# A change to a kernel

A Trainium2 kernel in Tile for eight cores. Each change is traced through the code before it is run; then its result is given, and at the end why.

## The inputs

From the reference program:

~~~python
D_MODEL = 1024
BATCH = 1
SEQ = 512
DEPTH = 2
SSM_WIDTH = D_MODEL // 2
SSM_GROUP = 16
SSM_GROUPS = SSM_WIDTH // SSM_GROUP
SSM_STATE = 64
SSM_DT_MIN = 1e-3
SSM_DT_MAX = 1e-1
RET_HEADS = 4
RET_QK_DIM = D_MODEL // 16
RET_V_DIM = 2 * RET_QK_DIM
RET_QK_WIDTH = RET_HEADS * RET_QK_DIM
RET_V_WIDTH = RET_HEADS * RET_V_DIM
RET_CHUNK = 128
RET_THETA = 10000.0
ATT_HEADS = 8
ATT_HEAD_DIM = 64
ATT_WIDTH = ATT_HEADS * ATT_HEAD_DIM
MOBA_BLOCK = 256
MOBA_TOPK = 3
ATT_Q_CHUNK = 128
ROPE_THETA = 500000.0
ROPE_DIM = ATT_HEAD_DIM // 4
N_BRANCH = 3
FFN_HIDDEN = 2816
CONV_WIDTH = 3
NORM_EPS = 1e-6
NEG_INF = -1e30
IN_SPLITS = [SSM_WIDTH, RET_QK_WIDTH, RET_QK_WIDTH, RET_V_WIDTH, RET_V_WIDTH,
             ATT_WIDTH, ATT_WIDTH, ATT_WIDTH, N_BRANCH * D_MODEL]
N_IN = sum(IN_SPLITS)
kernel_name = "hybrid_s5_retention_moba_convffn"
~~~

The reference program's inputs, by name, type and shape, before any split over the cores:

~~~text
x: bfloat16 [1, 512, 1024]
norm1_g: bfloat16 [2, 1024]
w_in: bfloat16 [2, 1024, 6656]
ssm_lambda_re: bfloat16 [2, 32, 64]
ssm_lambda_im: bfloat16 [2, 32, 64]
ssm_log_dt: bfloat16 [2, 32]
ssm_b_re: bfloat16 [2, 32, 64, 16]
ssm_b_im: bfloat16 [2, 32, 64, 16]
ssm_c_re: bfloat16 [2, 32, 16, 64]
ssm_c_im: bfloat16 [2, 32, 16, 64]
ssm_d: bfloat16 [2, 512]
ssm_w_glu: bfloat16 [2, 512, 512]
ret_gn_g: bfloat16 [2, 512]
attn_qn_g: bfloat16 [2, 64]
attn_kn_g: bfloat16 [2, 64]
w_br_ssm: bfloat16 [2, 512, 1024]
w_br_ret: bfloat16 [2, 512, 1024]
w_br_att: bfloat16 [2, 512, 1024]
w_o: bfloat16 [2, 1024, 1024]
norm2_g: bfloat16 [2, 1024]
ffn_w_up: bfloat16 [2, 1024, 5632]
ffn_conv_w: bfloat16 [2, 3, 5632]
ffn_conv_b: bfloat16 [2, 5632]
ffn_w_down: bfloat16 [2, 2816, 1024]
~~~

## The kernel

This version passes the check below. Parts that the changes do not touch are left out, as marked.

~~~python
import contextlib
import math
import numpy as np
import ml_dtypes
import concourse.bass as bass
import concourse.tile as tile
from concourse import mybir
F32 = mybir.dt.float32
F16 = mybir.dt.float16
BF16 = mybir.dt.bfloat16
ALU = mybir.AluOpType
ACTF = mybir.ActivationFunctionType
AXX = mybir.AxisListType.X
D = 1024
L = 512
NL = 2
EPS = 1e-6
NCHUNK = 2
T = L // NCHUNK
TH = T // 2
NT = T // 128
CS = 8
NH = TH // CS
NN = T // CS
FT = [(0, 128), (128, 128), (256, 96)]
MAGIC = 1.5 * 2.0 ** 23
TAGS = {"E": "B", "O": "C", "F": "D", "G": "A"}
STAG = {"junk": "q1", "r1": "q1", "r2": "q2", "BSP": "fng", "fnr2": "fnr", "fkr2": "fkr"}
TWO = {"p", "pts", "pr", "dgp", "mx", "sm", "vm", "rsq", "fth", "fgb", "fa1"}
# ... lines 30 to 98 left out
def kernel(tc, ins, outs):
    nc = tc.nc
    pid = nc.partition_id()
    Kernel(tc, nc, ins, outs, pid).run()
def weave(*gens):
    gens = list(gens)
    while gens:
        for g in list(gens):
            try:
                next(g)
            except StopIteration:
                gens.remove(g)
class Kernel:
    def __init__(self, tc, nc, ins, outs, pid):
        self.tc, self.nc, self.ins, self.outs, self.pid = tc, nc, ins, outs, pid
# ... lines 114 to 126 left out
    def mm(self, ch, shape=(128, 512), dt=F32):
        return self.pmm.tile(list(shape), dt, name=f"mm{ch}", tag=f"mm{ch}")
    def sc(self, shape=(128, 512), dt=F32):
        return self.psc.tile(list(shape), dt, name="sc", tag="sc")
    def st(self, ch, shape=(128, 512), dt=F32):
        return self.pst.tile(list(shape), dt, name=f"st{ch}", tag=f"st{ch}")
    def tmp(self, tag, shape, dt=F32):
        return self.tp.tile(list(shape), dt, name=tag, tag=tag, bufs=1 if tag in ("rb0", "rb1") else (2 if tag in TWO else NCHUNK))
    def stmp(self, tag, shape, dt=F32):
        return self.sup.tile(list(shape), dt, name=tag, tag=STAG.get(tag, tag))
    def act(self, out, in_, func, **kw):
        return self.nc.scalar.activation(out, in_, func, **kw)
    def stt(self, out, in0, scalar, in1, op0, op1):
        return self.nc.vector.scalar_tensor_tensor(out, in0, scalar, in1, op0, op1)
    def tt(self, out, a, b, op, eng=None):
        return (eng or self.nc.vector).tensor_tensor(out, a, b, op)
    def ts(self, out, a, s1, s2, op0, op1=None, eng=None):
        if op1 is None:
            return (eng or self.nc.vector).tensor_scalar(out, a, s1, None, op0)
        return (eng or self.nc.vector).tensor_scalar(out, a, s1, s2, op0, op1)
    def body(self):
        nc, cp = self.nc, self.cp
        f16, b16, f32, decay = _tables()
        df16 = nc.inline_tensor(f16, name="cf16")
        self.df16 = df16
        db16 = nc.inline_tensor(b16, name="cb16")
        df32 = nc.inline_tensor(f32, name="cf32")
        ddec = nc.inline_tensor(decay, name="cdec")
        n16 = f16.shape[1]
        self.x0tok = []
        for ch in range(NCHUNK):
            self.x0tok.append(self.ap.tile([128, NT, D], BF16, name=f"x0tok{ch}", tag=f"evB{ch}"))
        self.cb = cp.tile([128, 256], BF16, name="cb")
        nc.scalar.dma_start(out=self.cb[:], in_=db16[:, :])
        self.c16 = cp.tile([128, n16], F16, name="c16")
        nc.scalar.dma_start(out=self.c16[:, 1024:n16], in_=df16[:, 1024:n16])
        self.load_x0(0)
        self.c32 = cp.tile([128, f32.shape[1]], F32, name="c32")
        self.x0own = cp.tile([128, 4, 128], BF16, name="x0own")
        self.decay = cp.tile([128, L], F32, name="decay")
        c = self.c16
        self.COS, self.SIN = c[:, 0:512], c[:, 512:1024]
        self.PERM, self.ID16 = c[:, 1024:1152], c[:, 1152:1280]
        self.SWAP, self.NSWAP, self.ID2 = c[:, 1280:1408], c[:, 1408:1536], c[:, 1536:1664]
        self.IDB, self.MASK = self.cb[:, 0:128], self.cb[:, 128:256]
        self.ID32 = self.c32[:, 0:128]
        m = self.c32[:, 128:224]
        self.KIDX, self.NIDX, self.GM = m[:, 0:9], m[:, 9:25], m[:, 73:77]
        self.SGN, self.GQK = m[:, 77:78], m[:, 78:80]
        self.IDD = self.c32[:, 224:288]
        self.ones = cp.tile([128, 1], BF16, name="ones")
        nc.vector.memset(self.ones[:], 1.0)
        self.nhalf = cp.tile([128, 8], F32, name="nhalf")
        nc.vector.memset(self.nhalf[:], -0.5)
        wp = self.wp
        self.GP = wp.tile([128, 9, 320], F16, name="GP")
        self.BSP = wp.tile([128, 576], F16, name="BSP")
        self.KB = wp.tile([128, 8, 128], F16, name="KB")
        self.GLU = wp.tile([128, 8, 128], BF16, name="glu")
        self.W = [dict() for _ in range(NL)]
        self.S = {}
        self.load_small()
        nc.scalar.dma_start(out=self.c32[:], in_=df32[:, :])
        self.load_proj(0, lambda: self.load_x0(1))
        nc.sync.dma_start(out=self.decay[:], in_=ddec[bass.ds(self.pid, 1)].rearrange("o p f -> (o p) f"))
        nc.sync.dma_start(
            out=self.x0own[:],
            in_=self.ins["x"][0].rearrange("(a p) d -> p a d", p=128)[:, :, bass.ds(self.pid * 128, 128)],
        )
        self.load_glu(0)
        self.load_mid(0)
        self.load_ffn(0)
        self.prep_vec()
        self.prep_x0(0)
        self.norm0(0)
        self.prep_x0(1)
        self.norm0(1)
        self.prep_vec2()
        self.prep_tab()
        self.prep_small(0)
        weave(self.proj_qkv(0, 0))
        self.prep_ssm(0)
        self.retgate(0, 0)
        weave(self.attention(0, 0), self.gates(0, 0), self.ssm(0, 0))
        weave(self.retention(0, 0), self.proj_qkv(0, 1))
        self.prep_res()
        self.glu(0, 0)
        self.retgate(0, 1)
        weave(self.ssm(0, 1), self.attention(0, 1))
        self.merge(0, 0)
        self.load_proj(1)
        weave(self.retention(0, 1), self.gates(0, 1))
        self.wo(0, 0)
        self.glu(0, 1)
        self.prep_conv(0)
        self.merge(0, 1)
        self.load_glu(1)
        self.load_mid(1)
        self.load_ffn(1)
        self.norm(0, 0, "D")
        self.wo(0, 1)
        self.ffn(0, 0)
        self.norm(0, 1, "D")
        self.prep_ssm(1)
        self.prep_small(1)
        self.reduce(0, 0)
        self.norm(1, 0, "F")
        self.ffn(0, 1)
        self.reduce(0, 1)
        self.phase1(1, 0)
        self.norm(1, 1, "F")
        self.glu(1, 0)
        weave(self.ssm(1, 1), self.proj_qkv(1, 1))
        self.merge(1, 0)
        self.retgate(1, 1)
        self.wo(1, 0)
        weave(self.attention(1, 1), self.gates(1, 1))
        weave(self.retention(1, 1))
        self.norm(1, 0, "D")
        self.prep_conv(1)
        self.glu(1, 1)
        self.merge(1, 1)
        self.wo(1, 1)
        self.ffn(1, 0)
        self.norm(1, 1, "D")
        self.reduce(1, 0)
        self.ffn(1, 1)
        self.reduce(1, 1)
    def phase1(self, l, ch):
        weave(self.ssm(l, ch), self.proj_qkv(l, ch))
        self.retgate(l, ch)
        weave(self.attention(l, ch), self.gates(l, ch))
        weave(self.retention(l, ch))
    def mid(self, l, ch):
        self.glu(l, ch)
        self.merge(l, ch)
        self.wo(l, ch)
    def load_x0(self, ch):
        for a in range(NT):
            r = (ch * NT + a) * 128
            eng = self.nc.scalar if a == 1 and ch == 0 else self.nc.sync
            eng.dma_start(out=self.x0tok[ch][:, a, :], in_=self.ins["x"][0][r : r + 128, :])
    def load_proj(self, l, after=None):
        nc, pid = self.nc, self.pid
        w = self.W[l]
        src = self.ins["w_in"][l].rearrange("(k p) c -> p k c", p=128)
        def seg(name, width, parts, eng=nc.sync):
            t = self.wp.tile([128, 8, width], BF16, name=f"{name}{l}", tag=name)
            for o, off, n in parts:
                eng.dma_start(out=t[:, :, o : o + n], in_=src[:, :, bass.ds(off, n)])
            w[name] = t
        hp = pid * 64
        hh = (pid // 2) * 64
        other = (pid // 2) * 256 + 64 - pid * 64
        seg("wq", 128, [(0, hp + 2048, 64), (64, hh + 512, 64)])
        seg("wk", 128, [(0, hp + 2560, 64), (64, hh + 768, 64)])
        seg("wv", 192, [(0, hp + 3072, 64), (64, hp + 1024, 64), (128, other + 1024, 64)])
        if after is not None:
            after()
            nc.sync.dma_start(out=self.c16[:, 0:1024], in_=self.df16[:, 0:1024])
        seg("wu", 64, [(0, hp, 64)])
        seg("wgr", 64, [(0, hp + 1536, 64)])
        seg("wgt", 384, [(b * 128, pid * 128 + 3584 + b * 1024, 128) for b in range(3)])
    def load_small(self):
        nc, pid, ins = self.nc, self.pid, self.ins
        wp = self.wp
        g, e = nc.gpsimd, nc.scalar
        pg = wp.tile([12, 128], BF16, name="pg")
        g.dma_start(out=pg[0:8, :], in_=ins["norm1_g"][0].rearrange("(k p) -> k p", p=128))
        pl = wp.tile([24, 128], BF16, name="pl")
        for i, nm in enumerate(("ssm_lambda_re", "ssm_lambda_im")):
            e.dma_start(out=pl[i * 8 : i * 8 + 8, 0:64], in_=ins[nm].rearrange("l g p -> (l g) p"))
        ldt = wp.tile([128, 2, 4], BF16, name="ldt")
        g.dma_start(out=ldt[:], in_=ins["ssm_log_dt"][:, :].partition_broadcast(128))
        for i, nm in enumerate(("ssm_d", "ret_gn_g", "attn_qn_g", "attn_kn_g")):
            g.dma_start(out=pl[16 + 2 * i : 18 + 2 * i, 0:64], in_=ins[nm][:, :])
        ba1 = wp.tile([128, 8, 16], BF16, name="ba1")
        ba2 = wp.tile([128, 8, 16], BF16, name="ba2")
        bre = ins["ssm_b_re"].rearrange("l g p h -> p (l g) h")
        bim = ins["ssm_b_im"].rearrange("l g p h -> p (l g) h")
        g.dma_start(out=ba1[0:64], in_=bre)
        g.dma_start(out=ba1[64:128], in_=bim)
        g.dma_start(out=ba2[0:64], in_=bim)
        g.dma_start(out=ba2[64:128], in_=bre)
        cn = wp.tile([64, 2, 2, 64], BF16, name="cn")
        g.dma_start(out=cn[:, :, 0, :], in_=ins["ssm_c_re"].rearrange("l g h p -> (g h) l p"))
        g.dma_start(out=cn[:, :, 1, :], in_=ins["ssm_c_im"].rearrange("l g h p -> (g h) l p"))
        g.dma_start(out=pg[8:10, :], in_=ins["norm2_g"][:, bass.ds(pid * 128, 128)])
        g.dma_start(out=pg[10:12, :], in_=ins["norm1_g"][:, bass.ds(pid * 128, 128)])
        g.memset(self.GP[:], 0.0)
        g.memset(self.BSP[:], 0.0)
        g.memset(self.KB[:], 0.0)
        g.memset(self.GLU[:], 0.0)
        cw = wp.tile([4, 2, 2, 352], BF16, name="cw")
        for h in range(2):
            sl = bass.ds(pid * 352 + h * 2816, 352)
            g.dma_start(out=cw[0:3, :, h, :], in_=ins["ffn_conv_w"].rearrange("l j c -> j l c")[:, :, sl])
            g.dma_start(out=cw[3:4, :, h, :], in_=ins["ffn_conv_b"][:, :].unsqueeze(0)[:, :, sl])
        self.P = dict(pg=pg, pl=pl, ldt=ldt, cn=cn, ba1=ba1, ba2=ba2, cw=cw)
    def load_glu(self, l):
        nc, ins, glu = self.nc, self.ins, self.GLU
        gsrc = ins["ssm_w_glu"][l].rearrange("(r p) c -> p r c", p=64)
        nc.sync.dma_start(out=glu[0:64, :, 0:64], in_=gsrc)
        nc.sync.dma_start(out=glu[64:128, :, 64:128], in_=gsrc)
    def load_mid(self, l):
        nc, pid, ins, wp = self.nc, self.pid, self.ins, self.wp
        w = self.W[l]
        wra = wp.tile([128, 8, 128], BF16, name=f"wra{l}", tag="wra")
        nc.sync.dma_start(out=wra[0:64], in_=ins["w_br_ret"][l].rearrange("(r p) c -> p r c", p=64))
        nc.sync.dma_start(out=wra[64:128], in_=ins["w_br_att"][l].rearrange("(r p) c -> p r c", p=64))
        ws = wp.tile([128, 8, 128], BF16, name=f"ws{l}", tag="ws")
        ssrc = ins["w_br_ssm"][l].rearrange("(r p) c -> p r c", p=64)
        nc.sync.dma_start(out=ws[0:64], in_=ssrc)
        nc.sync.dma_start(out=ws[64:128], in_=ssrc)
        wo = wp.tile([128, 8, 128], BF16, name=f"wo{l}", tag="wo")
        nc.sync.dma_start(out=wo[:], in_=ins["w_o"][l].rearrange("(r p) c -> p r c", p=128))
        w.update(glu=self.GLU, wra=wra, ws=ws, wo=wo)
    def load_ffn(self, l):
        nc, pid, ins, wp = self.nc, self.pid, self.ins, self.wp
        w = self.W[l]
        src = ins["ffn_w_up"][l].rearrange("(k p) c -> p k c", p=128)
        up = wp.tile([128, 8, 704], BF16, name=f"up{l}", tag="up")
        for h in range(2):
            for k in range(0, 8, 4):
                nc.sync.dma_start(
                    out=up[:, k : k + 4, h * 352 : h * 352 + 352],
                    in_=src[:, k : k + 4, bass.ds(pid * 352 + h * 2816, 352)],
                )
        dn = wp.tile([128, 3, 1024], BF16, name=f"dn{l}", tag="dn")
        for i, (o, n) in enumerate(FT):
            nc.sync.dma_start(out=dn[0:n, i, :], in_=ins["ffn_w_down"][l][o : o + n, :])
        w.update(up=up, dn=dn)
    def prep_vec(self):
        nc, wp = self.nc, self.wp
        ps = self.st(0, (128, 12), BF16)
        nc.tensor.transpose(ps[:, 0:8], self.P["pg"][0:8], self.IDB[0:8, 0:8])
        pg = wp.tile([128, 8], F32, name="pgc")
        nc.vector.tensor_copy(pg[:], ps[:, 0:8])
        self.pg = pg
    def prep_vec2(self):
        nc, wp, P = self.nc, self.wp, self.P
        pl = P["pl"]
        nc.vector.tensor_copy(pl[:, 64:128], pl[:, 0:64])
        ps = self.st(1, (128, 40), BF16)
        nc.tensor.transpose(ps[:, 0:24], pl[:], self.IDB[0:24, 0:24])
        nc.tensor.transpose(ps[:, 24:36], P["pg"][:], self.IDB[0:12, 0:12])
        pc = wp.tile([128, 36], F32, name="pc")
        nc.vector.tensor_copy(pc[:], ps[:, 0:36])
        self.pc = pc
        for l in range(NL):
            w = self.W[l]
            w["g2"] = pc[:, 32 + l : 33 + l]
            w["g1n"] = pc[:, 35:36]
            w["dcol"], w["gn"] = pc[:, 16 + l : 17 + l], pc[:, 18 + l : 19 + l]
    def prep_small(self, l):
        nc, wp = self.nc, self.wp
        w, pc = self.W[l], self.pc
        gq = wp.tile([128, 2], F32, name=f"gq{l}")
        nc.vector.tensor_copy(gq[:], self.GQK)
        self.tt(gq[0:64, 0:1], pc[0:64, 20 + l : 21 + l], self.GQK[0:64, 0:1], ALU.mult)
        self.tt(gq[0:64, 1:2], pc[0:64, 22 + l : 23 + l], self.GQK[0:64, 1:2], ALU.mult)
        for src, tn in ((self.COS, "rtc"), (self.SIN, "rts")):
            t = wp.tile([128, 2, L], F16, name=f"{tn}{l}", tag=tn)
            for i in range(2):
                self.ts(t[:, i, :], src, gq[:, i : i + 1], None, ALU.mult)
            w[tn] = t
    def prep_conv(self, l):
        nc, wp = self.nc, self.wp
        w = self.W[l]
        pcw = self.st(1, (128, 6, 4), BF16)
        cwc = wp.tile([128, 6, 4], F32, name=f"cwc{l}")
        for h in range(2):
            for i, (o, n) in enumerate(FT):
                nc.tensor.transpose(pcw[0:n, i * 2 + h, :], self.P["cw"][:, l, h, o : o + n], self.IDB[0:4, 0:4])
        nc.vector.tensor_copy(cwc[:, 0:4, :], pcw[:, 0:4, :])
        nc.vector.tensor_copy(cwc[0:96, 4:6, :], pcw[0:96, 4:6, :])
        w["cwc"] = cwc
        hb = wp.tile([128, 3], F32, name=f"hb{l}")
        for i, (o, n) in enumerate(FT):
            self.ts(hb[0:n, i : i + 1], cwc[0:n, 2 * i, 3:4], 0.5, None, ALU.mult)
        w["hb"] = hb
        dg = wp.tile([128, 6, 3, 128], F16, name=f"dg{l}", tag="dg")
        for i, (o, n) in enumerate(FT):
            for h in range(2):
                for j in range(3):
                    self.ts(dg[0:n, i * 2 + h, j, 0:n], self.ID16[0:n, 0:n], cwc[0:n, i * 2 + h, j : j + 1], None, ALU.mult)
        w["dg"] = dg
    def prep_x0(self, ch):
        nc = self.nc
        if ch == 0:
            self.ss0 = self.cp.tile([128, 4], F32, name="ss0")
            self.x0T = []
            self.xres = []
        junk = self.stmp("junk", (128, D), BF16)
        xt = self.x0tok[ch]
        for a in range(NT):
            self.act(junk[:], xt[:, a, :], ACTF.Square, accum_out=self.ss0[:, ch * NT + a : ch * NT + a + 1])
        o = self.ap.tile([128, 8, T], F16, name=f"x0T{ch}", tag=f"evD{ch}")
        for k in range(0, 8, 2):
            ps = self.mm(ch, (128, 2, NT, 128), BF16)
            for q in range(2):
                for a in range(NT):
                    nc.tensor.transpose(ps[:, q, a, :], xt[:, a, (k + q) * 128 : (k + q + 1) * 128], self.IDB)
            for q in range(2):
                g = self.pg[:, k + q : k + q + 1]
                src = ps[:, q].rearrange("p a t -> p (a t)")
                if ch:
                    self.act(o[:, k + q, :], src, ACTF.Copy, scale=g)
                else:
                    self.ts(o[:, k + q, :], src, g, None, ALU.mult)
        self.x0T.append(o)
    def prep_res(self):
        nc = self.nc
        for ch in range(NCHUNK):
            ps = self.mm(ch, (128, NT, 128), BF16)
            for a in range(NT):
                nc.tensor.transpose(ps[:, a, :], self.x0own[:, ch * NT + a, :], self.IDB)
            t = self.ap.tile([128, T], F32, name=f"xres0_{ch}", tag=f"xF{ch}")
            self.act(t[:], ps[:].rearrange("p a t -> p (a t)"), ACTF.Copy)
            self.xres.append(t)
    def frac_sincos(self, turns, shape, s_out, c_out, pre, eng):
        r = self.stmp(pre + "r", shape)
        self.ts(r[:], turns, MAGIC, MAGIC, ALU.add, ALU.subtract, eng=eng)
        f = self.stmp(pre + "f", shape)
        self.tt(f[:], turns, r[:], ALU.subtract, eng=eng)
        g = self.stmp(pre + "g", shape)
        self.ts(g[:], f[:], 0.25, None, ALU.add, eng=eng)
        r2 = self.stmp(pre + "r2", shape)
        self.ts(r2[:], g[:], MAGIC, MAGIC, ALU.add, ALU.subtract, eng=eng)
        self.tt(g[:], g[:], r2[:], ALU.subtract, eng=eng)
        tp = 2.0 * math.pi * (1.0 - 1e-7)
        self.act(s_out, f[:], ACTF.Sin, scale=tp)
        self.act(c_out, g[:], ACTF.Sin, scale=tp)
    def prep_tab(self):
        nc, wp, P = self.nc, self.wp, self.P
        tt, ts, stmp = self.tt, self.ts, self.stmp
        pool = nc.gpsimd
        lam = self.pc
        lre, lim = lam[:, 0:8], lam[:, 8:16]
        dt = stmp("dt", (128, 8))
        self.act(dt[:], P["ldt"][:].rearrange("p l g -> p (l g)"), ACTF.Exp)
        ar = stmp("ar", (128, 8))
        tt(ar[:], lre, dt[:], ALU.mult)
        th = stmp("th", (128, 8))
        self.stt(th[:], lim, 1.0 / (2.0 * math.pi), dt[:], ALU.mult, ALU.mult)
        rr = stmp("thr", (128, 8))
        ts(rr[:], th[:], MAGIC, MAGIC, ALU.add, ALU.subtract)
        tt(th[:], th[:], rr[:], ALU.subtract)
        th8 = stmp("th8", (128, 8))
        ts(th8[:], th[:], 8.0, None, ALU.mult)
        rr8 = stmp("thr8", (128, 8))
        ts(rr8[:], th8[:], MAGIC, MAGIC, ALU.add, ALU.subtract)
        tt(th8[:], th8[:], rr8[:], ALU.subtract)
        bk = [128, 9, 8]
        kx = self.KIDX.unsqueeze(2).to_broadcast(bk)
        mag = stmp("mag", bk)
        tt(mag[:], ar[:].unsqueeze(1).to_broadcast(bk), kx, ALU.mult)
        self.act(mag[:], mag[:], ACTF.Exp)
        b25 = [128, 25, 8]
        ang = stmp("ang", b25)
        tt(ang[:, 0:9], th[:].unsqueeze(1).to_broadcast(bk), kx, ALU.mult)
        b16 = [128, 16, 8]
        tt(ang[:, 9:25], th8[:].unsqueeze(1).to_broadcast(b16), self.NIDX.unsqueeze(2).to_broadcast(b16), ALU.mult)
        sk, ck = stmp("sk", b25), stmp("ck", b25)
        self.frac_sincos(ang[:], b25, sk[:], ck[:], "fk", nc.vector)
        bn = [128, 8, 64]
        ts(sk[:, 9:25], sk[:, 9:25], self.SGN, None, ALU.mult, eng=pool)
        COSN = wp.tile(bn, F32, name="COSN")
        SINN = wp.tile(bn, F32, name="SINN")
        bo = [128, 8, 8, 8]
        def lo(t):
            return t[:, 9:17].rearrange("p n g -> p g n").unsqueeze(2).to_broadcast(bo)
        def hi(t):
            return t[:, 17:25].rearrange("p n g -> p g n").unsqueeze(3).to_broadcast(bo)
        def v4(t):
            return t[:].rearrange("p g (a b) -> p g a b", b=8)
        p1 = stmp("fnf", bn)
        tt(v4(p1), lo(ck), hi(ck), ALU.mult, eng=pool)
        p2 = stmp("fng", bn)
        tt(v4(p2), lo(sk), hi(sk), ALU.mult, eng=pool)
        tt(COSN[:], p1[:], p2[:], ALU.subtract, eng=pool)
        p3 = stmp("fnf", bn)
        tt(v4(p3), lo(ck), hi(sk), ALU.mult, eng=pool)
        p4 = stmp("fng", bn)
        tt(v4(p4), lo(sk), hi(ck), ALU.mult, eng=pool)
        tt(SINN[:], p3[:], p4[:], ALU.add, eng=pool)
        RHO = wp.tile(bn, F32, name="RHO")
        rho = wp.tile([128, 8], F32, name="rho")
        nc.vector.tensor_copy(rho[:], mag[:, 8, :])
        pool.tensor_copy(RHO[:], rho[:].unsqueeze(2).to_broadcast(bn))
        for ch in range(NCHUNK):
            pool.memset(RHO[:, :, ch * NN], 0.0)
        lr, li = wp.tile(bk, F32, name="lr"), wp.tile(bk, F32, name="li")
# ... lines 520 to 526 left out
        nr = stmp("nr", (128, 8))
        ts(nr[:], lr[:, 1, :], 1.0, None, ALU.subtract)
        wr, wi = wp.tile([128, 8], F32, name="wr"), wp.tile([128, 8], F32, name="wi")
        a, b = stmp("wa", (128, 8)), stmp("wb", (128, 8))
# ... lines 531 to 538 left out
        tt(wi[:], a2[:], den[:], ALU.mult)
        ts(P["ba2"][0:64], P["ba2"][0:64], -1.0, None, ALU.mult)
        cn4 = wp.tile([64, 2, 2, 2, 64], BF16, name="cn4")
        cn = P["cn"]
        nc.vector.tensor_copy(cn4[:, :, 0, 0, :], cn[:, :, 0, :])
        ts(cn4[:, :, 0, 1, :], cn[:, :, 1, :], -1.0, None, ALU.mult)
        ts(cn4[:, :, 1, 0, :], cn[:, :, 1, :], -1.0, None, ALU.mult)
        ts(cn4[:, :, 1, 1, :], cn[:, :, 0, :], -1.0, None, ALU.mult)
        for l in range(NL):
            g = slice(4 * l, 4 * l + 4)
            self.W[l].update(
                COSN=COSN[:, g, :], SINN=SINN[:, g, :], RHO=RHO[:, g, :], rho=rho[:, g],
# ... lines 551 to 553 left out
    def prep_ssm(self, l):
        nc, wp = self.nc, self.wp
        w = self.W[l]
        tt, ts, stmp = self.tt, self.ts, self.stmp
        pool = nc.gpsimd
        lr, li = w["lr"], w["li"]
        GP, BSP, KB = self.GP, self.BSP, self.KB
        bs = [128, 4, 16]
        wrb, wib = w["wr"].unsqueeze(2).to_broadcast(bs), w["wi"].unsqueeze(2).to_broadcast(bs)
        BS, BS2 = stmp("BS", bs), stmp("BS2", bs)
        t1, t2 = stmp("bt1", bs), stmp("bt2", bs)
        tt(t1[:], w["ba1"], wrb, ALU.mult)
        tt(t2[:], w["ba2"], wib, ALU.mult)
        tt(BS[:], t1[:], t2[:], ALU.add)
        t3, t4 = stmp("bt3", bs), stmp("bt4", bs)
        tt(t3[:], w["ba2"], wrb, ALU.mult)
        tt(t4[:], w["ba1"], wib, ALU.mult)
        tt(BS2[:], t3[:], t4[:], ALU.subtract)
        b4 = [128, 8, 4, 16]
        q1, q2 = stmp("q1", b4), stmp("q2", b4)
        tt(q1[:], BS[:].unsqueeze(1).to_broadcast(b4), lr[:, 0:8, :].unsqueeze(3).to_broadcast(b4), ALU.mult)
        tt(q2[:], BS2[:].unsqueeze(1).to_broadcast(b4), li[:, 0:8, :].unsqueeze(3).to_broadcast(b4), ALU.mult)
        WS = stmp("WS", (128, 8, 2, 64), F16)
        f1, f2 = q1[:].rearrange("p k g h -> p k (g h)"), q2[:].rearrange("p k g h -> p k (g h)")
        tt(WS[:, :, 0, :], f1, f2, ALU.add)
        self.act(WS[:, :, 1, :], WS[:, :, 0, :], ACTF.Copy)
        psw = self.st(1, (128, 8, 128), F16)
        for k in range(8):
            nc.tensor.transpose(psw[:, k, :], WS[:, k].rearrange("p d c -> p (d c)"), self.ID16)
        wsf = stmp("wsf", (128, 8, 128), F16)
        self.act(wsf[:], psw[:], ACTF.Copy)
        WT = wp.tile([128, 4, 8, 128], F16, name=f"WT{l}", tag="WT")
        for g in range(4):
            ts(WT[:, g], wsf[:], self.GM[:, g : g + 1], None, ALU.mult)
        w["WT"] = WT
        psn = self.st(1, (128, 128), BF16)
        for i in range(2):
            nc.tensor.transpose(psn[:, i * 64 : i * 64 + 64], w["cn4"][:, i].rearrange("q a p -> q (a p)"), self.IDB[0:64, 0:64])
        ca = stmp("ca", (128, 2, 4, 16))
        nc.vector.tensor_copy(ca[:].rearrange("p a g h -> p (a g h)"), psn[:])
        c4 = [128, 9, 4, 16]
        r1, r2 = stmp("r1", c4), stmp("r2", c4)
        tt(r1[:], ca[:, 0].unsqueeze(1).to_broadcast(c4), lr.unsqueeze(3).to_broadcast(c4), ALU.mult)
        tt(r2[:], ca[:, 1].unsqueeze(1).to_broadcast(c4), li.unsqueeze(3).to_broadcast(c4), ALU.mult)
        tt(GP[:].rearrange("p k (g c) -> p k g c", c=80)[:, :, :, 0:16], r1[:], r2[:], ALU.add)
        bv = BSP[:].rearrange("p (g c) -> p g c", c=144)
        for d in range(2):
            nc.vector.tensor_copy(bv[:, :, d * 64 : d * 64 + 16], BS[:])
        psk = self.st(1, (128, 8, 64))
        for g in range(4):
            nc.tensor.matmul(
                psk[:], BSP[:, g * 128 : g * 128 + 128], GP[:, 0:8, g * 64 : g * 64 + 64], start=(g == 0), stop=(g == 3)
            )
        k0 = stmp("k0", (128, 64))
        self.stt(k0[:], self.IDD, w["dcol"], psk[:, 0, :], ALU.mult, ALU.add)
        for h in range(2):
            r = slice(h * 64, h * 64 + 64)
            nc.vector.tensor_copy(KB[r, 0, r], k0[r, :])
            self.act(KB[r, 1:8, r], psk[r, 1:8, :], ACTF.Copy)
        w.update(GP=GP, KB=KB)
    def rsqrt(self, out, ssq, scale, n):
# ... lines 615 to 618 left out
        m, y, a = m[:, 0:n], y[:, 0:n], a[:, 0:n]
        self.ts(m, ssq, scale, EPS, ALU.mult, ALU.add)
        self.ts(a.bitcast(I32), m.bitcast(I32), 1, None, ALU.logical_shift_right)
        self.ts(y.bitcast(I32), a.bitcast(I32), -1.0, float(0x5F3759DF), ALU.mult, ALU.add)
        for it in range(2):
            self.stt(a, y, -0.5, y, ALU.mult, ALU.mult)
            self.tt(a, a, m, ALU.mult)
            self.stt(out if it == 1 else y, a, 1.5, y, ALU.add, ALU.mult)
    def bcast_rows(self, ps, col, rows, n=NT):
        for i in range(n):
            self.nc.tensor.matmul(
                ps[0:rows, i * 128 : i * 128 + 128],
                col[:, i : i + 1].to_broadcast([128, rows]),
                self.ID16,
                start=True,
                stop=True,
            )
    def norm_apply(self, ch, rcol, src):
        nc = self.nc
        ps = self.st(ch, (128, T))
        self.bcast_rows(ps, rcol, 128)
        rb = self.tmp(f"rb{ch}", (128, T), F16)
        self.act(rb[:], ps[:], ACTF.Copy)
        xn = self.ap.tile([128, 8, T], F16, name=f"xn{ch}", tag=f"xn{ch}")
        for k in range(0, 8, 2):
            self.tt(xn[:, k : k + 2, :], src(k), rb[:].unsqueeze(1).to_broadcast([128, 2, T]), ALU.mult)
        self.xn = getattr(self, "xn", {})
        self.xn[ch] = xn
    def norm0(self, ch):
        rc = self.tmp(f"rc{ch}", (128, NT), F16)
        self.rsqrt(rc[:], self.ss0[:, ch * NT : (ch + 1) * NT], 1.0 / D, NT)
        self.norm_apply(ch, rc, lambda k: self.x0T[ch][:, k : k + 2, :])
    def norm(self, l, ch, which):
        al = self.S[which, ch]
        st = self.tmp(f"nst{ch}", (128, NT))
        self.nc.vector.tensor_reduce(
            st[:], al[:, :, T : T + 2 * NT].bitcast(F32).rearrange("p r t -> p t r"), AXX, ALU.add
        )
        rc = self.tmp(f"rc{ch}", (128, NT), F16)
        self.rsqrt(rc[:], st[:], 1.0 / D, NT)
        self.norm_apply(ch, rc, lambda k: al[:, k : k + 2, 0:T])
    def exchange(self, key, ch, msg, shape, pattern, dt=F16, mode="repeat", raw=False):
        tc = self.tc
        after = getattr(self, "last", None)
        every = self.ap.tile(shape, dt, name=f"ev{key}{ch}", tag=f"ev{TAGS.get(key, key)}{ch}")
        with tc.collective(replica_groups=ALL8, shared_outs=[every[:]], sems=1, stream=f"s{ch}") as cc:
            (recv,) = cc.sems
            dst, src = every[:], msg
            if raw:
                dst, src = dst.bitcast(mybir.dt.uint16), src.bitcast(mybir.dt.uint16)
            with tc.issue_after(after) if after else contextlib.nullcontext():
                inc = cc.remote_dma_broadcast_einops(dst, src, remote_sem=recv, **{mode: pattern})
            self.last = [
                i for i in self.nc.cur_bb.bb.instructions
                if isinstance(i, mybir.InstRemoteDMABroadcastHostgenTriggerAnt)
            ][-1]
            cc.wait_inc(recv, inc, acquire=[every[:]])
        self.S[key, ch] = every
        return every
    def proj_u(self, l, ch):
        nc, w, xn = self.nc, self.W[l], self.xn[ch]
        ps = self.st(ch, (128, TH))
        for h in range(2):
            for k in range(8):
                nc.tensor.matmul(
                    ps[h * 64 : h * 64 + 64, :], w["wu"][:, k, :], xn[:, k, h * TH : (h + 1) * TH],
                    start=(k == 0), stop=(k == 7),
                )
        u = self.ap.tile([128, TH], F16, name=f"u{ch}", tag=f"u{ch}")
        self.act(u[:], ps[:], ACTF.Copy)
        self.S["u", ch] = u
    def ssm(self, l, ch):
        nc, w = self.nc, self.W[l]
        self.proj_u(l, ch)
        yield
        u = self.S["u", ch]
        nsl = slice(ch * NN, (ch + 1) * NN)
# ... lines 696 to 703 left out
        for h in range(2):
# ... lines 705 to 707 left out
            self.tt(sb[:, :, o], bp[h][:], w["SINN"][:, :, n], ALU.mult)
        yield
        zp = self.st(ch, (128, 4, NN))
        nc.tensor.matmul(zp[:], self.ID16, cb[:], start=True, stop=False)
        nc.tensor.matmul(zp[:], self.SWAP, sb[:], start=False, stop=True)
        z = self.ap.tile([128, 4, NN], F32, name=f"z{ch}", tag=f"z{ch}")
# ... lines 714 to 735 left out
        self.tt(sz[:], z[:], w["SINN"][:, :, nsl], ALU.mult)
        yield
        sp = self.st(ch, (128, 4, NN))
        nc.tensor.matmul(sp[:], self.ID16, cz[:], start=True, stop=False)
        nc.tensor.matmul(sp[:], self.NSWAP, sz[:], start=False, stop=True)
        Sp = self.ap.tile([128, 4, NN + 1], F16, name=f"Sp{ch}", tag=f"Sp{ch}")
# ... lines 742 to 746 left out
        self.S["Sp", ch] = Sp
        yield
        y = self.st(ch, (128, NH, 8))
        uv = u[:].rearrange("p (n j) -> p n j", j=8)
# ... lines 751 to 767 left out
        inner = self.tmp("inner", (128, TH))
        self.ts(inner[:], x2[:], 2.0 * c1 * 0.044715, 2.0 * c1, ALU.mult, ALU.add)
        self.tt(inner[:], inner[:], xh[:], ALU.mult)
        th = self.tmp("x2", (128, TH))
        self.act(th[:], inner[:], ACTF.Tanh)
        yg = self.ap.tile([128, TH], F16, name=f"yg{ch}", tag=f"yg{ch}")
        self.stt(yg[:], th[:], 1.0, xh[:], ALU.add, ALU.mult)
        self.S["yg", ch] = yg
        self.exchange("A", ch, yg[:], [128, 8, TH], "R p f -> S p R f")
    def proj_qkv(self, l, ch):
        nc, w, xn = self.nc, self.W[l], self.xn[ch]
        S = self.S
        ps = self.mm(ch, (128, 2, T))
        for i, nm in enumerate(("q", "k")):
            for k in range(8):
                nc.tensor.matmul(ps[:, i, :], w["w" + nm][:, k, :], xn[:, k, :], start=(k == 0), stop=(k == 7))
        sq = self.tmp("sqqk", (64, 2, T), BF16)
        self.act(sq[:], ps[0:64], ACTF.Square)
        raw = self.tmp("rawqk", (128, 2, T), F16)
        self.act(raw[:], ps[:], ACTF.Copy)
        yield
        ssq = self.st(ch, (128, 2, NT))
        for i in range(2):
            for a in range(NT):
                nc.tensor.matmul(ssq[:, i, a : a + 1], sq[:, i, a * 128 : a * 128 + 128], self.ones[0:64, :], start=True, stop=True)
        rq = self.tmp("rq", (128, 2, NT), F16)
        self.rsqrt(rq[:].rearrange("p a t -> p (a t)"), ssq[:].rearrange("p a t -> p (a t)"), 1.0 / 64, 2 * NT)
        tsl = slice(ch * T, (ch + 1) * T)
        cc = self.tmp("rcqk", (128, 2, T), F16)
        ss = self.tmp("rsqk", (128, 2, T), F16)
        self.tt(cc[:], raw[:], w["rtc"][:, :, tsl], ALU.mult)
        self.tt(ss[:], raw[:], w["rts"][:, :, tsl], ALU.mult)
        v = self.ap.tile([128, NT, 192], F16, name=f"v{ch}", tag=f"v{ch}")
        ps = self.mm(ch, (128, NT, 192))
        for a in range(NT):
            for k in range(8):
                nc.tensor.matmul(ps[:, a, :], xn[:, k, a * 128 : a * 128 + 128], w["wv"][:, k, :], start=(k == 0), stop=(k == 7))
        nm = self.tmp("vm", (128, NT))
        nc.vector.tensor_reduce(nm[:], ps[:, :, 64:192], AXX, ALU.add, negate=True)
        self.ts(nm[:], nm[:], 1.0 / 128, None, ALU.mult)
        self.act(v[:, :, 0:64], ps[:, :, 0:64], ACTF.Copy)
        self.tt(v[:, :, 64:192], ps[:, :, 64:192], nm[:].unsqueeze(2).to_broadcast([128, NT, 128]), ALU.add)
        S["v", ch] = v
        yield
        po = self.mm(ch, (128, 2, T))
        nc.tensor.matmul(po[:], self.ID16, cc[:], start=True, stop=False)
        nc.tensor.matmul(po[:], self.PERM, ss[:], start=False, stop=True)
        pb = self.st(ch, (64, 2 * T))
        self.bcast_rows(pb, rq[:].rearrange("p a t -> p (a t)"), 64, 2 * NT)
        rb = self.tmp("rbq", (64, 2, T), F16)
        self.act(rb[:].rearrange("p a t -> p (a t)"), pb[:], ACTF.Copy)
        o = self.ap.tile([128, 2, T], F16, name=f"qk{ch}", tag=f"qk{ch}")
        self.tt(o[0:64], po[0:64], rb[:], ALU.mult)
        self.act(o[64:128], po[64:128], ACTF.Copy)
        S["qT", ch], S["kT", ch] = o[:, 0, :], o[:, 1, :]
        S["b1", ch] = self.ap.tile([128, T], F16, name=f"b1{ch}", tag=f"b1{ch}")
    def attention(self, l, ch):
        nc, S = self.nc, self.S
        yp = self.mm(ch, (128, T))
        for i in range(NT):
            gi = ch * NT + i
            nk = gi + 1
            sp = self.sc((128, nk, 128))
            for c2 in range(ch + 1):
                n = NT if c2 < ch else i + 1
                last = c2 == ch
                nc.tensor.matmul(
                    sp[:, c2 * NT : c2 * NT + n, :].rearrange("p a t -> p (a t)"),
                    S["qT", ch][0:64, i * 128 : i * 128 + 128],
                    S["kT", c2][0:64, 0 : n * 128],
                    start=(c2 == 0), stop=False, skip_group_check=True,
                )
            nc.tensor.matmul(sp[:, gi, :], self.IDB, self.MASK, start=False, stop=True, skip_group_check=True)
            spf = sp[:].rearrange("p a t -> p (a t)")
            yield
            mx = self.tmp("mx", (128, 1))
            nc.vector.tensor_reduce(mx[:], spf, AXX, ALU.max, negate=True)
            p = self.tmp("p", (128, 4, 128), F16)
            sm = self.tmp("sm", (128, 1))
            self.act(p[:, 0:nk, :].rearrange("p a t -> p (a t)"), spf, ACTF.Exp, bias=mx[:], accum_out=sm[:])
            nc.vector.reciprocal(sm[:], sm[:])
            dg = self.tmp("dgp", (128, 128), F16)
            self.ts(dg[:], self.ID2, sm[:], None, ALU.mult)
            yield
            pt = self.sc((128, 4, 128))
            for m in range(nk):
                nc.tensor.matmul(pt[:, m, :], p[:, m, :], dg[:], start=True, stop=True)
            pts = self.tmp("pts", (128, 4, 128), F16)
            if i % 2:
                self.act(pts[:, 0:nk, :], pt[:, 0:nk, :], ACTF.Copy)
            else:
                nc.vector.tensor_copy(pts[:, 0:nk, :], pt[:, 0:nk, :])
            for m in range(nk):
                nc.tensor.matmul(
                    yp[64:128, i * 128 : i * 128 + 128], S["v", m // NT][:, m % NT, 0:64], pts[:, m, :],
                    start=(m == 0), stop=(m == nk - 1),
                )
        self.act(S["b1", ch][64:128, :], yp[64:128, :], ACTF.Copy)
    def retgate(self, l, ch):
        nc, w, xn = self.nc, self.W[l], self.xn[ch]
        ps = self.mm(ch, (64, T))
        for k in range(8):
            nc.tensor.matmul(ps[:], w["wgr"][:, k, :], xn[:, k, :], start=(k == 0), stop=(k == 7))
        th = self.tmp("grt", (64, T), F16)
        self.act(th[:], ps[:], ACTF.Tanh, scale=0.5)
        gs = self.tmp("gs", (64, T), F16)
        self.stt(gs[:], th[:], 1.0, ps[:], ALU.add, ALU.mult)
        self.S["gs", ch] = gs
    def retention(self, l, ch):
        nc, S, w = self.nc, self.S, self.W[l]
        gs = S["gs", ch]
        op = self.mm(ch, (128, T))
        nkt = (ch + 1) * NT
        for m in range(nkt):
            off = max(0, m - ch * NT) * 128
            n = T - off
            sp = self.sc((128, n))
            nc.tensor.matmul(
                sp[:], S["kT", m // NT][64:128, (m % NT) * 128 : (m % NT) * 128 + 128], S["qT", ch][64:128, off:T],
                start=True, stop=True,
            )
            yield
            d0 = ch * T + off - m * 128
            pr = self.tmp("pr", (128, T), F16)
            self.tt(pr[:, 0:n], sp[:], self.decay[:, d0 : d0 + n], ALU.mult)
            nc.tensor.matmul(
                op[:, off:T], S["v", m // NT][:, m % NT, 64:192], pr[:, 0:n],
                start=(m == 0), stop=(m == nkt - 1), skip_group_check=True,
            )
        yield
        sq = self.tmp("osq", (128, T), BF16)
        self.act(sq[:], op[:], ACTF.Square)
        ssq = self.st(ch, (128, NT))
        for a in range(NT):
            nc.tensor.matmul(ssq[:, a : a + 1], sq[:, a * 128 : a * 128 + 128], self.ones[:], start=True, stop=True)
        t1 = self.tmp("ret1", (64, T))
        self.stt(t1[:], op[0:64, :], w["gn"][0:64, :], gs[:], ALU.mult, ALU.mult)
        rc = self.tmp("orc", (128, NT), F16)
        self.rsqrt(rc[:], ssq[:], 1.0 / 128, NT)
        pb = self.st(ch, (64, T))
        self.bcast_rows(pb, rc, 64)
        self.tt(S["b1", ch][0:64, :], pb[:], t1[:], ALU.mult)
        self.exchange("B", ch, S["b1", ch][:], [128, 8, T], "R p f -> S p R f")
    def gates(self, l, ch):
        nc, w, xn = self.nc, self.W[l], self.xn[ch]
        tg = self.ap.tile([128, 3, T], F16, name=f"tg{ch}", tag=f"tg{ch}")
        for b0, n in ((1, 2), (0, 1)):
            ps = self.mm(ch, (128, n, T))
            for b in range(n):
                for k in range(8):
                    c = (b0 + b) * 128
                    nc.tensor.matmul(ps[:, b, :], w["wgt"][:, k, c : c + 128], xn[:, k, :], start=(k == 0), stop=(k == 7))
                yield
            self.act(tg[:, b0 : b0 + n, :], ps[:], ACTF.Tanh, scale=0.5)
        self.S["tg", ch] = tg
    def glu(self, l, ch):
        nc, w, S = self.nc, self.W[l], self.S
        ps = self.st(ch, (128, TH))
        for r in range(8):
            nc.tensor.matmul(ps[:], w["glu"][:, r, :], S["A", ch][:, r, :], start=(r == 0), stop=(r == 7))
        th = self.tmp("glt", (128, TH), F16)
        self.act(th[:], ps[:], ACTF.Tanh, scale=0.5)
        ys = self.ap.tile([128, TH], F16, name=f"ys{ch}", tag=f"ys{ch}")
        self.stt(ys[:], th[:], 1.0, S["yg", ch][:], ALU.add, ALU.mult)
        self.exchange("G", ch, ys[:], [128, 8, TH], "R p f -> S p R f")
    def merge(self, l, ch):
        nc, w, S = self.nc, self.W[l], self.S
        tg = S["tg", ch]
        ms = []
        zr, za = self.mm(ch, (128, T)), self.mm(ch, (128, T))
        for r in range(8):
            nc.tensor.matmul(zr[:], w["wra"][0:64, r, :], S["B", ch][0:64, r, :], start=(r == 0), stop=(r == 7))
            nc.tensor.matmul(za[:], w["wra"][64:128, r, :], S["B", ch][64:128, r, :], start=(r == 0), stop=(r == 7))
        for b, z in ((1, zr), (2, za)):
            m = self.tmp(f"mg{b}", (128, T), F16)
            self.stt(m[:], tg[:, b, :], 1.0, z[:], ALU.add, ALU.mult)
            ms.append(m)
        s1 = self.tmp("mgs", (128, T), F16)
        self.tt(s1[:], ms[0][:], ms[1][:], ALU.add)
        zs = [self.mm(ch, (128, TH)), self.mm(ch, (128, TH))]
        for r in range(8):
            for h in range(2):
                p = slice(h * 64, h * 64 + 64)
                nc.tensor.matmul(zs[h][:], w["ws"][p, r, :], S["G", ch][p, r, :], start=(r == 0), stop=(r == 7))
        m0 = self.tmp("mg0", (128, T), F16)
        for h in range(2):
            o = slice(h * TH, (h + 1) * TH)
            self.stt(m0[:, o], tg[:, 0, o], 1.0, zs[h][:], ALU.add, ALU.mult)
        mo = self.ap.tile([128, T], F16, name=f"mo{ch}", tag=f"mo{ch}")
        self.tt(mo[:], s1[:], m0[:], ALU.add)
        self.exchange("C", ch, mo[:], [128, 8, T], "R p f -> S p R f")
    def residual_out(self, ch, ps, scale, g, key):
        nc = self.nc
        xr = self.xres[ch]
        xo = self.ap.tile([128, T], F32, name=f"x{key}{ch}", tag=f"x{key}{ch}")
        self.stt(xo[:], ps, scale, xr[:], ALU.mult, ALU.add)
        self.xres[ch] = xo
        if g is None:
            return
        msg = self.ap.tile([128, T + 2 * NT], F16, name=f"m{key}{ch}", tag=f"m{key}{ch}")
        sq = self.tmp("xsq", (128, T), BF16)
        self.act(sq[:], xo[:], ACTF.Square)
        self.ts(msg[:, 0:T], xo[:], g, None, ALU.mult)
        ssq = self.st(ch, (128, NT))
        for a in range(NT):
            nc.tensor.matmul(ssq[:, a : a + 1], sq[:, a * 128 : a * 128 + 128], self.ones[:], start=True, stop=True)
        nc.vector.tensor_copy(msg[:, T : T + 2 * NT].bitcast(F32), ssq[:])
        self.exchange(key, ch, msg[:], [128, 8, T + 2 * NT], "R p f -> S p R f", raw=True)
    def wo(self, l, ch):
        nc, w, S = self.nc, self.W[l], self.S
        ps = self.mm(ch, (128, T))
        for r in range(8):
            nc.tensor.matmul(ps[:], w["wo"][:, r, :], S["C", ch][:, r, :], start=(r == 0), stop=(r == 7))
        self.residual_out(ch, ps[:], 0.25, w["g2"], "D")
    def ffn(self, l, ch):
        nc, w, S, xn = self.nc, self.W[l], self.S, self.xn[ch]
        hr = self.ap.tile([128, 6, T + 2], F16, name=f"hr{ch}", tag=f"hr{ch}")
        if ch == 0:
            nc.gpsimd.memset(hr[:, :, 0:2], 0.0)
        else:
            pv = S["hr", ch - 1]
            nc.vector.tensor_copy(hr[:, 0:4, 0:2], pv[:, 0:4, T : T + 2])
            nc.vector.tensor_copy(hr[0:96, 4:6, 0:2], pv[0:96, 4:6, T : T + 2])
        S["hr", ch] = hr
        a = self.ap.tile([128, 3, T], F16, name=f"fa{ch}", tag=f"fa{ch}")
        for i, (o, n) in enumerate(FT):
            ps = self.mm(ch, (128, 2, T))
            for h in range(2):
                for k in range(8):
                    nc.tensor.matmul(
                        ps[0:n, h, :], w["up"][:, k, h * 352 + o : h * 352 + o + n], xn[:, k, :],
                        start=(k == 0), stop=(k == 7),
                    )
            nc.vector.tensor_copy(hr[0:n, 2 * i, 2 : T + 2], ps[0:n, 0, :])
            self.act(hr[0:n, 2 * i + 1, 2 : T + 2], ps[0:n, 1, :], ACTF.Copy)
            cp = self.st(ch, (128, 2, T))
            for h in range(2):
                for t in range(3):
                    nc.tensor.matmul(
                        cp[0:n, h, :], w["dg"][0:n, 2 * i + h, t, 0:n], hr[0:n, 2 * i + h, t : t + T],
                        start=(t == 0), stop=(t == 2),
                    )
            th = self.tmp("fth", (128, T), F16)
            self.act(th[0:n, :], cp[0:n, 0, :], ACTF.Tanh, scale=0.5, bias=w["hb"][0:n, i : i + 1])
            gb = self.tmp("fgb", (128, T), F16)
            self.act(gb[0:n, :], cp[0:n, 0, :], ACTF.Identity, scale=0.5, bias=w["hb"][0:n, i : i + 1])
            a1 = self.tmp("fa1", (128, T), F16)
            self.stt(a1[0:n, :], th[0:n, :], 1.0, gb[0:n, :], ALU.add, ALU.mult)
            self.stt(a[0:n, i, :], cp[0:n, 1, :], w["cwc"][0:n, 2 * i + 1, 3:4], a1[0:n, :], ALU.add, ALU.mult)
        me = self.ap.tile([128, 8, T], F16, name=f"me{ch}", tag=f"xn{ch}")
        for c in range(0, 8, 2):
            ps = self.mm(ch, (128, 2, T))
            for q in range(2):
                for i, (o, n) in enumerate(FT):
                    nc.tensor.matmul(
                        ps[:, q, :], w["dn"][0:n, i, (c + q) * 128 : (c + q) * 128 + 128], a[0:n, i, :],
                        start=(i == 0), stop=(i == 2),
                    )
            if (c // 2) % 2:
                nc.vector.tensor_copy(me[:, c : c + 2, :], ps[:])
            else:
                self.act(me[:, c : c + 2, :], ps[:], ACTF.Copy)
        self.exchange("E", ch, me[:], [128, 8, T], "R p S f -> S p R f", mode="rearrange")
    def reduce(self, l, ch):
        nc, w, S = self.nc, self.W[l], self.S
        ps = self.mm(ch, (128, T))
        for r in range(8):
            nc.tensor.matmul(ps[:], self.ID16, S["E", ch][:, r, :], start=(r == 0), stop=(r == 7))
        self.residual_out(ch, ps[:], 1.0, w["g1n"] if l + 1 < NL else None, "F")
        if l + 1 == NL:
            self.finish(ch)
    def finish(self, ch):
        nc = self.nc
        ps = self.mm(ch, (128, NT, 128))
        for a in range(NT):
            nc.tensor.transpose(ps[:, a, :], self.xres[ch][:, a * 128 : a * 128 + 128], self.ID32)
        om = self.ap.tile([128, NT, 128], BF16, name=f"om{ch}")
        nc.vector.tensor_copy(om[:], ps[:])
        oa = self.exchange("O", ch, om[:], [128, NT, 1024], "R p a c -> S p a (R c)", dt=BF16)
        dst = self.outs[0][0].rearrange("(q p) d -> p q d", p=128)[:, ch * NT : (ch + 1) * NT, :]
        nc.sync.dma_start(out=dst, in_=oa[:])
~~~

## The check

Each version is built for the chip and then run in the instruction-level simulator with its race detector on. The run must end, and the outputs must be finite and agree with the reference within bounds. A version can fail by a data race, a semaphore race, a deadlock, NaN or inf, wrong values, a read of memory that it has not written, or a refusal by the build. The simulator fills memory that was never written with NaN and refuses most reads of bytes that still belong to an earlier tile. Tile gives a tile its slot at its first write; tiles of one tag take their slots in the order in which the code first writes them, while other ready work may be reordered; a deadlock over slots is found when the kernel is built. The race detector takes semaphore waits and drains, with what follows from them, as order. Queue order serves between TensorE's matmuls and transposes, except in the row-tile case below; on another engine it does not order a compute instruction's write after an earlier compute instruction's read, whatever the distance. It also counts as data races, when nothing orders them, two engines on one PSUM bank and 32-partition quadrant, reads included; two matmuls from different row tiles of one tiling mode into one bank and quadrant; and two Pool instructions in which different Q7 cores both read or both write the same 16 partitions, the cores being counted from each operand's start partition. A wait on an engine's compute instruction covers its earlier compute instructions. Most reads of SBUF or PSUM bytes last written under another tensor's name are refused, padding included.

## Change 1, to the kernel above

~~~diff
--- before.py
+++ after.py
@@ -207,15 +207,15 @@
         weave(self.proj_qkv(0, 0))
         self.prep_ssm(0)
         self.retgate(0, 0)
-        weave(self.attention(0, 0), self.gates(0, 0), self.ssm(0, 0))
-        weave(self.retention(0, 0), self.proj_qkv(0, 1))
+        weave(self.attention(0, 0), self.retention(0, 0), self.ssm(0, 0), self.proj_qkv(0, 1))
+        weave(self.gates(0, 0))
         self.prep_res()
         self.glu(0, 0)
         self.retgate(0, 1)
-        weave(self.ssm(0, 1), self.attention(0, 1))
+        weave(self.ssm(0, 1), self.attention(0, 1), self.retention(0, 1))
         self.merge(0, 0)
         self.load_proj(1)
-        weave(self.retention(0, 1), self.gates(0, 1))
+        weave(self.gates(0, 1))
         self.wo(0, 0)
         self.glu(0, 1)
         self.prep_conv(0)
@@ -225,10 +225,10 @@
         self.load_ffn(1)
         self.norm(0, 0, "D")
         self.wo(0, 1)
+        self.prep_small(1)
+        self.prep_ssm(1)
         self.ffn(0, 0)
         self.norm(0, 1, "D")
-        self.prep_ssm(1)
-        self.prep_small(1)
         self.reduce(0, 0)
         self.norm(1, 0, "F")
         self.ffn(0, 1)
@@ -240,8 +240,8 @@
         self.merge(1, 0)
         self.retgate(1, 1)
         self.wo(1, 0)
-        weave(self.attention(1, 1), self.gates(1, 1))
-        weave(self.retention(1, 1))
+        weave(self.attention(1, 1), self.retention(1, 1))
+        weave(self.gates(1, 1))
         self.norm(1, 0, "D")
         self.prep_conv(1)
         self.glu(1, 1)
@@ -255,8 +255,8 @@
     def phase1(self, l, ch):
         weave(self.ssm(l, ch), self.proj_qkv(l, ch))
         self.retgate(l, ch)
-        weave(self.attention(l, ch), self.gates(l, ch))
-        weave(self.retention(l, ch))
+        weave(self.attention(l, ch), self.retention(l, ch))
+        weave(self.gates(l, ch))
     def mid(self, l, ch):
         self.glu(l, ch)
         self.merge(l, ch)
@@ -409,7 +409,7 @@
         for i, (o, n) in enumerate(FT):
             for h in range(2):
                 for j in range(3):
-                    self.ts(dg[0:n, i * 2 + h, j, 0:n], self.ID16[0:n, 0:n], cwc[0:n, i * 2 + h, j : j + 1], None, ALU.mult)
+                    self.ts(dg[0:n, i * 2 + h, j, 0:n], self.ID16[0:n, 0:n], cwc[0:n, i * 2 + h, j : j + 1], None, ALU.mult, eng=nc.gpsimd)
         w["dg"] = dg
     def prep_x0(self, ch):
         nc = self.nc
~~~

### Trace

1. The hunks, in order.
 - (a) Layer 0: `attention(0,0)`, `retention(0,0)`, `ssm(0,0)` and `proj_qkv(0,1)` become one weave, with `gates(0,0)` after it. This touches tags `mm0`, `mm1`, `sc`, `st0`, `st1`, tile `b10`, and exchanges A and B of stream `s0`.
 - (b) `retention(0,1)` joins the `ssm(0,1)`/`attention(0,1)` weave, and `gates(0,1)` is left alone after `load_proj(1)`. This touches `mm1`, `sc`, `st1`, `b11`, `tg1`.
 - (c) `prep_small(1)` and `prep_ssm(1)` move before `ffn(0,0)` and swap order. This touches `rtc`, `rts`, `WT`, GP, BSP, KB, `st1`.
 - (d) Layer 1 chunk 1: attention is woven with retention, then gates.
 - (e) `phase1` gets the same change, used for (1,0).
 - (f) The 18 `dg` products in `prep_conv` go to GpSimd.

2. Hunk (a), PSUM slots. Attention holds `yp = self.mm(ch, (128, T))` and retention holds `op = self.mm(ch, (128, T))`, both `mm0`, at once. The pool lines are left out, but `merge` keeps `zr` and `za` open together on one `mm{ch}` tag while their matmuls alternate, so the tag likely has at least two slots. `proj_qkv(0,1)` uses `mm1`. With gates moved out, no third `mm0` tile is first written inside the weave. No shortage of `mm` slots follows.

3. Hunk (a), `sc`. Among the tiles of attention and retention, first writes run in the order attention sp0, retention sp0, retention sp1, attention pt0, attention sp1.
 - Sp0 of attention is read by the max and the Exp in round 2, before retention sp1 is first written.
 - Sp0 of retention is read by the decay product in round 2, before pt0.
 - Attention sp1 needs pt0 or retention sp1 gone. The `pts` copy frees pt0, and the decay product that frees retention sp1 waits on nothing attention does later.
 There is no cycle.

4. Hunk (a), `st0`. Retention's `ssq` and `pb` share it with `ssm`. `ssq` is released by `rsqrt` before `pb` is first written, and neither is held over a yield. Some `ssm` lines are left out, but no visible read of an `ssm` tile depends on a retention result, so no cycle can be shown.

5. Hunk (a), tile `b10`. Can the B message leave before both halves are written? `proj_qkv(0,0)` only creates the tile: `S["b1", ch] = self.ap.tile([128, T], F16, ...)`. Two writers fill it:
 - attention's last line, `self.act(S["b1", ch][64:128, :], yp[64:128, :], ACTF.Copy)`;
 - retention's `self.tt(S["b1", ch][0:64, :], pb[:], t1[:], ALU.mult)`.
 Retention then sends all 128 partitions: `self.exchange("B", ch, S["b1", ch][:], ...)`. Formerly retention ran wholly after attention's weave, so the order in the code supplied the second half first.

6. Rounds of the new weave for chunk 0, with T = 256 and NT = 2.
 - Attention, two yields per i: round 1 i=0 scores; round 2 softmax; round 3 transposes, value product, then i=1 scores; round 4 i=1 softmax; round 5 i=1 products, then the write of `b1[64:128]`.
 - Retention, `nkt = (0 + 1) * 2 = 2`: round 1 m=0 scores; round 2 decay product m=0 and scores m=1; round 3 decay product m=1, then the yield after the loop; round 4 norm, write of `b1[0:64]`, exchange B.
 Attention is first in the list, but its round 4 stops at the second yield of i=1. Exchange B is therefore issued in round 4, ahead of the round 5 write.

7. Could scheduling repair that? Tile derives dependencies from the order in which accesses are traced. The broadcast's read of `b10` rows 64 to 127 is traced before attention's write, so that write becomes one that must follow the read. The reader has no producer for those rows. No schedule can turn it round, and because the pair is ordered it is not a race. Nothing else writes rows 64 to 127 of this tile, which is the first of tag `b10` and gets its slot at retention's write of rows 0 to 63. The broadcast reads 64 partitions × 512 bytes that have never been written.

8. Consequence downstream: `merge(0,0)` feeds `S["B", ch][64:128, r, :]` to `za`, so the unwritten contents (NaN filler) would reach the residual if the read itself were let through.

9. Hunk (b), chunk 1. Attention again ends in round 5. Retention has nkt = 4: four yields in the loop, the fifth after it, and the exchange in round 6. The attention half of `b11` is traced first, so this order holds by one round. `gates(0,1)` writes `tg1` before `merge(0,1)`, and stood after `load_proj(1)` already; the release of the old `wgt` tile depends on all its readers. Nothing new arises.

10. Hunk (c). GP, KB and `WT` of layer 0 are last read in `ssm(0,1)`, and `rtc`/`rts` in `proj_qkv(0,1)`, both earlier in the code. `ffn(0,0)` reads none of them. `prep_ssm` reads nothing `prep_small` writes, so the swap is neutral.

11. Hunks (d) and (e). `(1,1)` has the six-round retention of step 9. `phase1(1,0)` has nkt = 2, so it repeats step 6: exchange B in round 4, attention's write in round 5, this time over bytes a former `b10` tile held. That is a second instance, met later.

12. Hunk (f). Output `dg`, inputs `ID16` and the `cwc` column are all in SBUF, each starting at partition 0. Each Q7 core keeps to its own 16 partitions in every operand, so no cross-core pair forms. The Trainium skill's GPSIMD page bars only PSUM here, and `cwc` was already copied out of `pcw` by VectorE. The engine is legal.

13. Weighing: the certain fault, on every schedule, is the layer 0 chunk 0 broadcast of `b10` before its upper half exists. It precedes the layer 1 repeat. The expected first failure is the read of memory never written; a report as NaN from the filler is the nearest alternative.

Verdict before the run: it reads memory that it has not written, or goes out of bounds (chance of passing: 3 in 100).

### Result

The version read memory that it had not written, or went out of bounds.

~~~text
concourse.bass_interp.WorkerFailure: Worker process crashed during simulation: 2 (exit code 1), 8 (exit code 1)
Worker 2 raised RuntimeError: Attempt to read data for sbuf tensor b10_512 (id: 105) accessed memory that's partially uninitialized
(The other workers' errors are in this exception's `raised`, and on stderr.)
~~~

## Trying a fix

Steps 5 to 7 found it: worker 2's refused read of `b10_512` (id 105) is chunk 0's exchange B in round 4, before attention's round 5 fills partitions 64 to 127. Step 11 names the same slip in `phase1(1, 0)`; one yield inside `retention` mends both.

~~~diff
--- before.py
+++ after.py
@@ -908,4 +908,5 @@
         self.bcast_rows(pb, rc, 64)
         self.tt(S["b1", ch][0:64, :], pb[:], t1[:], ALU.mult)
+        yield
         self.exchange("B", ch, S["b1", ch][:], [128, 8, T], "R p f -> S p R f")
     def gates(self, l, ch):
~~~

Chunk 0's exchange B moves to round 5. Attention stands earlier in each list and writes its half in that round, so the broadcast waits for both halves; chunk 1 sends in round 7. No PSUM tile of `retention` is used after the new yield. The remaining risk is a fault the first one hid: slot order with the left-out `ssm` lines, or the moved preparation and GpSimd products. None is visible. Chance of passing: 84 in 100.

The patched version passed the check.

The pass confirms the cause and shows no second fault in the simulator; it was not run on a chip. The patch cures the fault: both halves are traced before the send. The pass proves no hunk alone. All of the change is kept; chunk 1, already safe, sends one round later. The cure rests on list order, attention before retention; sending after each weave would mend it without that.

## Why change 1 failed

Tile takes dependencies from the order in which the code traces accesses. A read of a tile traced before a writer of rows that it covers makes that writer wait for the reader, so the pair is ordered, hence no race, and where nothing wrote those rows earlier, the read has no producer for them.

In the passing kernel the exchange was safe because attention's weave had finished before retention's began.

A chip would be harmed (not run): `merge` multiplies `S["B", ch][64:128, r, :]`, so leftover SBUF bytes would enter the residual.

The trace in hindsight. Steps 5 to 7 decided it: two writers of one tile, then a hand count of rounds. They hold when recounted, as does step 9's margin of one round for chunk 1. Steps 2, 3 and 11 rest on unprinted pool sizes: step 2 ("the tag likely has at least two slots"), step 3 ("Attention sp1 needs pt0 or retention sp1 gone") and step 11 ("bytes a former `b10` tile held"). Step 4 leaves left-out `ssm` lines open. Step 11's second instance in `phase1(1,0)` is real in the code, though no run showed it alone; the patched version removes it through the same yield. Since that version keeps the new weaves, the moved preparation calls and the GpSimd `dg` products, its pass settles the doubts of steps 2, 3, 4, 10 and 12 for the check.

To carry over. When two generators that fill halves of one tile are woven together, count the yields of each for every chunk and confirm that the one sending the whole tile does so after the other's write is traced. Where both fall in one round, their order in the list decides. Before the patch, chunk 1 was safe by a single round.
